# A change to a kernel

A Trainium2 kernel in Tile for eight cores. Each change is traced through the code before it is run; then its result is given, and at the end why.

## The inputs

From the reference program:

~~~python
D_MODEL = 1024
BATCH = 1
SEQ = 256
DEPTH = 2
RET_HEADS = 4
RET_QK_DIM = D_MODEL // RET_HEADS
RET_V_DIM = 2 * RET_QK_DIM
RET_QK_TOTAL = RET_HEADS * RET_QK_DIM
RET_V_TOTAL = RET_HEADS * RET_V_DIM
RET_IN_COLS = 2 * RET_QK_TOTAL + 2 * RET_V_TOTAL
RET_CHUNK = 128
ROPE_BASE = 10000.0
CONV_WIDTH = 3
D_FF = 7 * D_MODEL // 2
N_EXPERTS = 8
TOP_K = 2
NORM_EPS = 1e-6
kernel_name = "hybrid_retention_shortconv_moe"
_drawn_inputs = setup_float32
def setup_float32(seed: int = 0) -> dict:
    key = jax.random.key(0)
    ks = jax.random.split(key, 24)
    def w(k, shape, fan_in):
        return jax.random.normal(k, shape, jnp.float32) * (fan_in ** -0.5)
    def gain(k):
        return 1.0 + 0.02 * jax.random.normal(k, (D_MODEL,), jnp.float32)
    return {
        "x": jax.random.normal(ks[0], (BATCH, SEQ, D_MODEL), jnp.float32),
        "norm_mix0": gain(ks[1]),
        "ret_w_in": w(ks[2], (D_MODEL, RET_IN_COLS), D_MODEL),
        "ret_w_out": w(ks[3], (RET_V_TOTAL, D_MODEL), RET_V_TOTAL),
        "norm_ffn0": gain(ks[4]),
        "ffn_w_gate": w(ks[5], (D_MODEL, D_FF), D_MODEL),
        "ffn_w_up": w(ks[6], (D_MODEL, D_FF), D_MODEL),
        "ffn_w_down": w(ks[7], (D_FF, D_MODEL), D_FF),
        "norm_mix1": gain(ks[8]),
        "conv_w_in": w(ks[9], (D_MODEL, 3 * D_MODEL), D_MODEL),
        "conv_w": w(ks[10], (CONV_WIDTH, D_MODEL), CONV_WIDTH),
        "conv_w_out": w(ks[11], (D_MODEL, D_MODEL), D_MODEL),
        "norm_ffn1": gain(ks[12]),
        "moe_router": w(ks[13], (D_MODEL, N_EXPERTS), D_MODEL),
        "moe_w_gate": w(ks[14], (N_EXPERTS, D_MODEL, D_FF), D_MODEL),
        "moe_w_up": w(ks[15], (N_EXPERTS, D_MODEL, D_FF), D_MODEL),
        "moe_w_down": w(ks[16], (N_EXPERTS, D_FF, D_MODEL), D_FF),
        "norm_final": gain(ks[17]),
    }
def setup_float32(seed=0):
    import zlib
    import numpy as np
    out = dict(_drawn_inputs(seed))
    spreads = {}
    factors = {}
    for name, (base, spread) in spreads.items():
        noise = np.random.default_rng([zlib.crc32(name.encode()), seed]).standard_normal(out[name].shape)
        drawn = base * np.exp(spread * noise) if base else spread * noise
        out[name] = __import__('jax').numpy.asarray(drawn.astype(out[name].dtype))
    for name, factor in factors.items():
        out[name] = (out[name] * factor).astype(out[name].dtype)
    return out
def setup_inputs():
    return {k: jnp.asarray(v).astype(jnp.bfloat16) for k, v in setup_float32(0).items()}
~~~

## The kernel

This version passes the check below. Parts that the changes do not touch are left out, as marked.

~~~python
import numpy as np
import ml_dtypes
from concourse import mybir
import concourse.bass as bass
BF = mybir.dt.bfloat16
HF = mybir.dt.float16
F32 = mybir.dt.float32
I32 = mybir.dt.int32
U32 = mybir.dt.uint32
ALU = mybir.AluOpType
ACT = mybir.ActivationFunctionType
AX = mybir.AxisListType
CORES = ("core_a", "core_b", "hbm")
EPS = 1e-6
SYNC = mybir.DependencyInfo(mybir.DependencyClass.Sync, mybir.DependencyReason.DATA)
D = 1024
FF = 3584
def input_shard_spec():
    return {
        "ret_w_out": (CORES, None),
        "norm_ffn0": (CORES,),
        "ffn_w_gate": (None, CORES),
# ... lines 23 to 32 left out
def _tables():
    d = 256
    inv = 10000.0 ** (-np.arange(0, d, 2, dtype=np.float64) / d)
    ang = inv[:, None] * np.arange(256, dtype=np.float64)[None, :]
    rope = np.concatenate([np.cos(ang), np.sin(ang)], axis=1)
    lg = np.log(1.0 - 2.0 ** (-5.0 - np.arange(4, dtype=np.float64)))
    diff = np.arange(256)[None, :] - np.arange(128)[:, None]
    dec = np.where(diff[None] >= 0, np.exp(np.maximum(diff, 0)[None] * lg[:, None, None]), 0.0) / 16.0
    dec = np.repeat(dec, 2, axis=0).reshape(8 * 128, 256)
    hot = np.zeros((8, 128, 16), np.float32)
    for r in range(8):
        hot[r, :, r] = 1.0
        hot[r, :, 8] = r
    sel = np.zeros((8, 8, 128), np.float32)
    for r in range(8):
        h = r // 2
        sel[r, 2 * h:2 * h + 2] = 1.0 / 512
    bf = ml_dtypes.bfloat16
    return rope.astype(bf), dec.astype(bf), hot.reshape(8 * 128, 16), sel.reshape(64, 128).astype(bf)
def kernel(tc, ins, outs):
    nc = tc.nc
    tabs = [nc.inline_tensor(t, name=f"tab{i}") for i, t in enumerate(_tables())]
    with tc.sbuf_pool(name="persist", bufs=1) as P, tc.sbuf_pool(name="big", bufs=1) as BP:
        bufs = [
            P.tile([128, 2, 8, 128], BF, name="rX"),
            P.tile([128, 2, 8, 128], BF, name="gX"),
            P.tile([128, 8, 2, 128], BF, name="h3all"),
            P.tile([8, 256], BF, name="ssr"),
            P.tile([8, 256], F32, name="ss1"),
            P.tile([8, 256], F32, name="ss2"),
            P.tile([128, 8, 18], F32, name="lgr"),
        ]
        with tc.collective(replica_groups=[list(range(8))], shared_outs=[t[:] for t in bufs], sems=26) as cc:
            with tc.manual_schedule():
                _body(tc, ins, outs[0], cc, P, BP, bufs, tabs)
def _body(tc, ins, out, cc, P, BP, bufs, tabs):
    nc = tc.nc
    V, S, G, T, Y = nc.vector, nc.scalar, nc.gpsimd, nc.tensor, nc.sync
    x = ins["x"]
    sems = list(cc.sems)
    rX, gX, h3all, ssr, ss1, ss2, lgr = bufs
    rope_d, dec_d, hot_d, sel_d = tabs
    def quarters(t):
        v = t[:].rearrange("p a b c -> p (a b c)")
        return [v[:, q * 512:(q + 1) * 512].rearrange("p (r f) -> p r f", r=8) for q in range(4)]
    mr, fin = quarters(rX), quarters(gX)
    WGU = 16384
    E0 = 7 * WGU
    R4, R5, R6 = 4 * WGU, 5 * WGU, 6 * WGU
    place = {
        "wq": E0, "wro": E0 + 16384, "wfg": E0 + 20480, "wfd": E0 + 34816, "wci": E0 + 43008, "wco": E0 + 49152,
        "t1": R6, "t2": R6 + 2048, "gt": R6 + 4096, "sg": R6 + 6144, "qk": R6 + 8192, "diag": R6 + 10240,
        "rb0": R6 + 11264, "mask": R6 + 12288, "junk": R6 + 13312, "dec2": R6 + 15360,
        "x_sb": R5, "xT": R5 + 4096, "v": R5 + 8192, "osq": R5 + 9216, "aT": R5 + 10240, "orb": R5 + 11264,
        "rope": R5 + 12288, "dec": R5 + 13312, "sT": R5 + 13824, "orow": R5 + 14592, "xo": R5 + 15104,
        "tg": E0 + 1024, "ts": E0 + 3072, "hh": E0 + 5120, "h1g": E0, "rb1": E0 + 8192,
        "r2": E0 + 9216, "cg": E0 + 10240, "u": E0 + 11264, "yv": E0 + 12320, "yb": E0 + 13344, "yT": E0 + 14368,
        "h3s": E0 + 14880, "lgs": E0 + 15392,
        "xg": E0 + 7168, "xTo": E0 + 13344, "gfr": E0 + 47104, "hT": E0, "wd0": E0 + 16384, "wd1": E0 + 30720, "wd2": 0, "wd3": WGU, "hgf": E0 + 45056, "yt": E0 + 49152,
    }
    def sb(shape, dt, name, bufs=1, tag=None):
        if name in place:
            return BP.tile(shape, dt, name=name, offset=place[name], tag=name, bufs=bufs)
        return P.tile(shape, dt, name=name, tag=tag or name, bufs=bufs)
    def xch(dst, src, **kw):
        sem = sems.pop(0)
        inc = cc.remote_dma_broadcast_einops(dst, src, remote_sem=sem, **kw)
        cc.wait_inc(sem, inc, acquire=[dst])
    def a2a(dst, src):
        xch(dst, src, rearrange="R P S F -> S P R F")
    def ag(dst, src):
        xch(dst, src, repeat="R p f -> S p R f")
    def ag_rows(dst, src):
        xch(dst, src, repeat="R p f -> S (R p) f")
    WINDOW = 6
    queue = []
    def ld(dst, src):
        i = Y.dma_start(out=dst, in_=src)
        if len(queue) >= WINDOW:
            tc.add_manual_dep(i.ins, queue[-WINDOW].name, SYNC, reason="bounded prefetch queue")
        queue.append(i.ins)
    x_src = x[0].rearrange("(h p) d -> p h d", p=128)
    x_sb = sb([128, 2, 1024], BF, "x_sb")
    gl0 = sb([8, 128], BF, "gl0")
    gl = sb([13, 128], BF, "gl")
    for h in range(2):
        Y.dma_start(out=x_sb[:, h, :], in_=x_src[:, h, :])
    S.dma_start(out=gl0[:], in_=ins["norm_mix0"].rearrange("(k p) -> k p", p=128))
    S.dma_start(out=gl[0:8, :], in_=ins["norm_ffn1"].rearrange("(k p) -> k p", p=128))
    S.dma_start(out=gl[8:9, :], in_=ins["norm_ffn0"].rearrange("(o d) -> o d", o=1))
    S.dma_start(out=gl[9:10, :], in_=ins["norm_mix1"].rearrange("(o d) -> o d", o=1))
    S.dma_start(out=gl[10:13, :], in_=ins["conv_w"][:, :])
    pid = Y.partition_id()
    hd = pid // 2
    wq = sb([128, 8, 1024], BF, "wq")
    win = ins["ret_w_in"].rearrange("(k p) c -> p k c", p=128)
    rope = sb([128, 2, 256], BF, "rope")
    dec = sb([128, 256], BF, "dec")
    sel = sb([8, 128], BF, "sel")
    xo = sb([128, 2, 128], BF, "xo")
    wro = sb([128, 2, 1024], BF, "wro")
    wfg = sb([128, 8, 896], BF, "wfg")
    wfd = sb([112, 4, 1024], BF, "wfd")
    wci = sb([128, 8, 384], BF, "wci")
    wco = sb([128, 1024], BF, "wco")
    rtr = sb([128, 8], BF, "rtr")
    hot = sb([128, 16], F32, "hot")
    offs = [1024 + hd * 256, hd * 256, 2048 + pid * 256, 4096 + pid * 256]
    for j, o in enumerate(offs):
        for kh in range(2):
# ... lines 143 to 145 left out
        if j == 1:
            Y.dma_start(out=dec[:], in_=dec_d[bass.ds(pid * 128, 128), :])
    for e in range(2):
        Y.dma_start(out=wro[:, e, :], in_=ins["ret_w_out"][e * 128:(e + 1) * 128, :])
    Y.dma_start(out=sel[:], in_=sel_d[bass.ds(pid * 8, 8), :])
    Y.dma_start(out=xo[:], in_=x_src[:, :, bass.ds(pid * 128, 128)])
    gsrc = ins["ffn_w_gate"].rearrange("(k p) c -> p k c", p=128)
    usrc = ins["ffn_w_up"].rearrange("(k p) c -> p k c", p=128)
    for k in range(8):
        ld(wfg[:, k, 0:448], gsrc[:, k, :])
        ld(wfg[:, k, 448:896], usrc[:, k, :])
    for kk in range(4):
        for j in range(2):
            ld(wfd[:, kk, j * 512:(j + 1) * 512], ins["ffn_w_down"][kk * 112:(kk + 1) * 112, j * 512:(j + 1) * 512])
    wcs = ins["conv_w_in"].rearrange("(k p) c -> p k c", p=128)
    for j in (1, 2, 0):
        for kh in range(4):
            ld(wci[:, kh * 2:kh * 2 + 2, j * 128:(j + 1) * 128], wcs[:, kh * 2:kh * 2 + 2, bass.ds(j * 1024 + pid * 128, 128)])
    for e in range(2):
        ld(wco[:, e * 512:(e + 1) * 512], ins["conv_w_out"][:, e * 512:(e + 1) * 512])
    ld(rtr[:], ins["moe_router"][:, :])
    ld(hot[:], hot_d[bass.ds(pid * 128, 128), :])
    wgs = ins["moe_w_gate"][0].rearrange("(k p) f -> p k f", p=128)
    wus = ins["moe_w_up"][0].rearrange("(k p) f -> p k f", p=128)
    wgu = []
    def load_gu(c):
        t = BP.tile([128, 8, 2, 512], BF, name=f"wgu{c}", offset=c * WGU, tag=f"wgu{c}")
        wgu.append(t)
        for k in range(8):
            ld(t[:, k, 0, :], wgs[:, k, c * 512:(c + 1) * 512])
            ld(t[:, k, 1, :], wus[:, k, c * 512:(c + 1) * 512])
    for c in range(5):
        load_gu(c)
    ident = sb([128, 128], BF, "ident")
    identf = sb([128, 128], F32, "identf")
    ident8 = sb([128, 128], BF, "ident8")
    upper = sb([128, 128], BF, "upper")
    ones = sb([128, 128], BF, "ones")
    onesf = sb([128, 128], F32, "onesf")
# ... lines 185 to 190 left out
    G.affine_select(out=identf[:], in_=identf[:], compare_op=ALU.not_equal, fill=1.0, base=0, pattern=[[-1, 128]], channel_multiplier=1)
    V.tensor_copy(ident[:], identf[:])
    V.memset(epst[:], EPS)
    V.memset(onesf[:], 1.0)
    V.memset(ones[:], 1.0)
    V.memset(onesd[:], 1.0 / D)
    G.memset(upper[:], 0.0)
    G.affine_select(out=upper[:], in_=upper[:], compare_op=ALU.is_ge, fill=1.0, base=0, pattern=[[-1, 128]], channel_multiplier=1)
    G.iota(iota[:], pattern=[[1, 256]], base=0, channel_multiplier=0, allow_small_or_imprecise_dtypes=True)
    G.tensor_scalar(ident8[:], identf[:], 0.125, None, op0=ALU.mult)
    scr = sb([128, 1], F32, "scr")
    def rsqrt(o, i, scale=1.0):
        S.activation(o, i, ACT.Abs_reciprocal_sqrt, scale=scale, bias=epst[:])
    def preload(f):
        S.activation(scr[:], epst[:], f)
    xTo = sb([128, 256], F32, "xTo")
    xg = sb([128, 256], F32, "xg")
    h1T = sb([128, 256], F32, "h1T")
    h2T = sb([128, 256], F32, "h2T")
    h3T = sb([128, 256], F32, "h3T")
    hg = sb([128, 256], BF, "hg")
    sqT = sb([128, 256], F32, "sqT")
    ssrow = sb([1, 256], F32, "ssrow")
    rbc = sb([128, 256], F32, "rbc")
    gfin = sb([128, 1024], BF, "gfin")
    g8 = sb([128, 24], F32, "g8")
    rtg = sb([128, 8], F32, "rtg")
    with tc.psum_pool(name="pw", bufs=1) as PW:
        psa = tc.psum_pool(name="psa", bufs=7)
        PS = psa.__enter__()
        wt = PW.tile([128, 512], F32, name="wt")
        def ps():
            return PS.tile([128, 512], F32, name="ps", tag="ps")
        def psb():
            return PS.tile([128, 1024], BF, name="psb", tag="ps")
        def warm(n):
            for _ in range(n):
                T.matmul(wt[:], zer[:, 0:128], zer[:], start=True, stop=True)
# ... lines 229 to 231 left out
        ssq = sb([128, 2], F32, "ssq")
        rt = sb([128, 2], F32, "rt")
        rt2 = sb([128, 2], F32, "rt2")
        junk = sb([128, 1024], BF, "junk")
        xT = sb([128, 8, 256], BF, "xT")
        pts = [psb(), psb()]
        def xtr(h):
            for k in range(8):
                T.transpose(pts[k // 4][:, (k % 4) * 256 + h * 128:(k % 4) * 256 + h * 128 + 128], x_sb[:, h, k * 128:(k + 1) * 128], ident[:])
        xtr(0)
        S.activation(junk[:], x_sb[:, 0, :], ACT.Square, accum_out=ssq[:, 0:1])
        pg = psb()
        T.transpose(pg[:, 0:8], gl0[:], ident[0:8, 0:8])
        V.tensor_copy(g8[:, 0:8], pg[:, 0:8])
        xtr(1)
        for k in range(8):
# ... lines 248 to 250 left out
            else:
                V.tensor_scalar(xT[:, k, :], src, g8[:, k:k + 1], None, op0=ALU.mult)
        S.activation(junk[:], x_sb[:, 1, :], ACT.Square, accum_out=ssq[:, 1:2])
        rsqrt(rt[:], ssq[:], 1.0 / D)
        preload(ACT.Silu)
        diag = sb([128, 256], F32, "diag")
        G.tensor_tensor(rt2[:], rt[:], rt[:], op=ALU.mult)
        for h in range(2):
            G.tensor_scalar(diag[:, h * 128:(h + 1) * 128], identf[:], rt[:, h:h + 1], None, op0=ALU.mult)
        def proj(col, pdst, c0):
            for k in range(8):
                T.matmul(pdst[:, c0:c0 + 256], wq[:, k, col:col + 128], xT[:, k, :], start=(k == 0), stop=(k == 7))
        qk = sb([128, 2, 2, 256], BF, "qk")
        t1 = sb([128, 2, 256], F32, "t1")
        t2 = sb([128, 2, 256], F32, "t2")
        cos = rope[:, 0:1, :].to_broadcast([128, 2, 256])
        sin = rope[:, 1:2, :].to_broadcast([128, 2, 256])
        rb0 = sb([128, 256], F32, "rb0")
        mask = sb([128, 256], F32, "mask")
        dec2 = sb([128, 128], F32, "dec2")
        for w in range(2):
# ... lines 272 to 277 left out
            V.tensor_tensor(qk[:, w, 0, :], t1[:, 0, :], t2[:, 1, :], op=ALU.subtract)
            V.tensor_tensor(qk[:, w, 1, :], t1[:, 1, :], t2[:, 0, :], op=ALU.add)
        v = sb([128, 2, 256], BF, "v")
        pv_ = ps()
        for h in range(2):
            for k in range(8):
                T.matmul(pv_[:, h * 256:(h + 1) * 256], xT[:, k, h * 128:(h + 1) * 128], wq[:, k, 512:768], start=(k == 0), stop=(k == 7))
        S.copy(v[:], pv_[:].rearrange("p (a b) -> p a b", a=2))
        pr = ps()
        T.matmul(pr[:, 0:256], onesf[:], diag[:], start=True, stop=True)
        S.copy(rb0[:], pr[:, 0:256])
        G.tensor_tensor(mask[:], dec[:], rb0[:], op=ALU.mult)
        G.tensor_tensor(dec2[:], dec[:, 0:128], rb0[:, 128:256], op=ALU.mult)
        pS = ps()
        for dt in range(2):
            T.matmul(pS[:, 0:256], qk[:, 0, dt, 0:128], qk[:, 1, dt, :], start=(dt == 0), stop=(dt == 1))
        for dt in range(2):
            T.matmul(pS[:, 256:384], qk[:, 0, dt, 128:256], qk[:, 1, dt, 128:256], start=(dt == 0), stop=(dt == 1))
        sT = sb([128, 384], BF, "sT")
        V.scalar_tensor_tensor(sT[:, 0:256], pS[:, 0:256], rt2[:, 0:1], mask[:], op0=ALU.mult, op1=ALU.mult)
        V.scalar_tensor_tensor(sT[:, 256:384], pS[:, 256:384], rt2[:, 1:2], dec2[:], op0=ALU.mult, op1=ALU.mult)
        pgt = ps()
        for dt in range(2):
            proj(768 + dt * 128, pgt, dt * 256)
        gt = sb([128, 2, 256], F32, "gt")
        sg = sb([128, 2, 256], F32, "sg")
        V.tensor_tensor(gt[:], pgt[:].rearrange("p (a b) -> p a b", a=2), rb0[:].unsqueeze(1).to_broadcast([128, 2, 256]), op=ALU.mult)
        S.activation(sg[:], gt[:], ACT.Silu)
# ... lines 306 to 309 left out
        H = [slice(0, 128), slice(128, 256)]
# ... lines 311 to 327 left out
        sgo = sb([128, 2, 8, 128], BF, "sgo", tag="b4")
        orb = sb([128, 256], F32, "orb")
        def banks():
            return [ps(), ps()]
        def col(pp_, r):
            return pp_[r // 4][:, (r % 4) * 128:(r % 4 + 1) * 128]
        def v4(t):
            return t[:].rearrange("p (a b) -> p a b", a=4)
        def bc(t, h, n, parts=128):
            return t[0:parts, H[h]].unsqueeze(1).to_broadcast([parts, n, 128])
        pyo = []
# ... lines 339 to 344 left out
        ptx = psb()
# ... lines 346 to 350 left out
        S.activation(xg[:], ptx[:, 0:256], ACT.Copy, scale=g8[:, 16:17])
# ... lines 352 to 358 left out
        for c in range(5, 7):
            load_gu(c)
        warm(5)
        def psum8(h):
            p = ps()
            for r in range(8):
                T.matmul(p[:, 0:128], ident[:], rX[:, h, r, :], start=(r == 0), stop=(r == 7))
            return p
        def ssum(hT_, dst_ss, h):
            S.activation(sqT[:, H[h]], hT_[:, H[h]], ACT.Square)
            p = ps()
            T.matmul(p[0:1, 0:128], onesf[:, 0:1], sqT[:, H[h]], start=True, stop=True)
            S.copy(ssrow[:, H[h]], p[0:1, 0:128])
            ag_rows(dst_ss[:, H[h]], ssrow[:, H[h]])
        def rstd(dst, ss, h):
            p2 = ps()
            T.matmul(p2[:, 0:128], onesd[:], ss[:, H[h]], start=True, stop=True)
            rsqrt(dst[:, H[h]], p2[:, 0:128])
        def res1(h):
            p = psum8(h)
            V.scalar_tensor_tensor(hg[:, H[h]], p[:, 0:128], g8[:, 16:17], xg[:, H[h]], op0=ALU.mult, op1=ALU.add)
            ag(gX[:, h], hg[:, H[h]])
            V.tensor_tensor(h1T[:, H[h]], p[:, 0:128], xTo[:, H[h]], op=ALU.add)
        h1g = sb([128, 256], F32, "h1g")
# ... lines 383 to 386 left out
        V.tensor_scalar(h1g[:], h1T[:], g8[:, 17:18], None, op0=ALU.mult)
        warm(3)
        hh = sb([112, 2, 4, 128], HF, "hh")
        tgs = {}
        def gu(h, mm):
            pgu = ps()
            for j in range(2):
                m = mm * 2 + j
                for w in range(2):
                    c = w * 448 + m * 112
                    for k in range(8):
                        T.matmul(pgu[0:112, (j * 2 + w) * 128:(j * 2 + w + 1) * 128], wfg[:, k, c:c + 112], gX[:, h, k, :],
                                 start=(k == 0), stop=(k == 7))
            tgs[h, mm] = pgu[0:112, :].rearrange("p (j w f) -> p j w f", j=2, w=2)
        def act(h, mm):
            pv4 = tgs[h, mm]
            tg = sb([112, 2, 128], F32, "tg", bufs=2)
            ts_ = sb([112, 2, 128], F32, "ts", bufs=2)
            V.tensor_tensor(tg[:], pv4[:, :, 0, :], bc(rbc, h, 2, 112), op=ALU.mult)
            S.activation(ts_[:], tg[:], ACT.Silu)
            V.tensor_tensor(hh[:, h, mm * 2:mm * 2 + 2, :], ts_[:], pv4[:, :, 1, :], op=ALU.mult)
        sg2 = sb([128, 2, 8, 128], BF, "sg2", tag="b4")
        def evac8(dst, py):
            S.copy(dst[:, 0:4, :], v4(py[0]))
            V.tensor_copy(dst[:, 4:8, :], v4(py[1]))
        def down(h):
            py = banks()
            for r in range(8):
                for k in range(4):
                    T.matmul(col(py, r), wfd[:, k, r * 128:(r + 1) * 128], hh[:, h, k, :], start=(k == 0), stop=(k == 3))
            evac8(sg2[:, h], py)
            a2a(rX[:, h], sg2[:, h])
        def res2(h):
            p = psum8(h)
            V.tensor_tensor(h2T[:, H[h]], p[:, 0:128], rbc[:, H[h]], op=ALU.mult)
            V.scalar_tensor_tensor(hg[:, H[h]], h2T[:, H[h]], g8[:, 17:18], h1g[:, H[h]], op0=ALU.mult, op1=ALU.add)
            ag(gX[:, h], hg[:, H[h]])
            V.tensor_tensor(h2T[:, H[h]], h2T[:, H[h]], h1T[:, H[h]], op=ALU.add)
        gu(0, 0)
        rstd(rbc, ss1, 0)
        rstd(rbc, ss1, 1)
        preload(ACT.Silu)
        act(0, 0)
        gu(0, 1)
# ... lines 431 to 440 left out
        rb1 = sb([128, 256], F32, "rb1")
# ... lines 442 to 446 left out
        yT = sb([128, 256], BF, "yT")
        G.memset(u[:, 0:2], 0.0)
        sg3 = sb([128, 2, 8, 128], BF, "sg3", tag="b4")
        def conv_in(h):
            pc = ps()
            for j in (1, 2, 0):
                for k in range(8):
                    T.matmul(pc[:, j * 128:(j + 1) * 128], wci[:, k, j * 128:(j + 1) * 128], gX[:, h, k, :], start=(k == 0), stop=(k == 7))
            return pc
        def conv_mid(h, pc):
            hs = H[h]
            b0 = h * 128
            V.tensor_tensor(r2[:, hs], rb1[:, hs], rb1[:, hs], op=ALU.mult)
            V.tensor_tensor(cg[:, hs], pc[:, 128:256], r2[:, hs], op=ALU.mult)
            V.tensor_tensor(u[:, b0 + 2:b0 + 130], cg[:, hs], pc[:, 256:384], op=ALU.mult)
            V.tensor_scalar(yv[:, hs], u[:, b0 + 2:b0 + 130], g8[:, 20:21], None, op0=ALU.mult)
            V.scalar_tensor_tensor(yv[:, hs], u[:, b0 + 1:b0 + 129], g8[:, 19:20], yv[:, hs], op0=ALU.mult, op1=ALU.add)
            V.scalar_tensor_tensor(yv[:, hs], u[:, b0:b0 + 128], g8[:, 18:19], yv[:, hs], op0=ALU.mult, op1=ALU.add)
            V.tensor_tensor(yb[:, hs], pc[:, 0:128], rb1[:, hs], op=ALU.mult)
            V.tensor_tensor(yT[:, hs], yv[:, hs], yb[:, hs], op=ALU.mult)
        def conv_out(h):
            py = banks()
            for r in range(8):
                T.matmul(col(py, r), wco[:, r * 128:(r + 1) * 128], yT[:, H[h]], start=True, stop=True)
            evac8(sg3[:, h], py)
            a2a(rX[:, h], sg3[:, h])
        pcA = conv_in(0)
        rstd(rb1, ss2, 0)
# ... lines 475 to 480 left out
        rstd(rb1, ss2, 1)
# ... lines 482 to 509 left out
        psa.__exit__(None, None, None)
        psb_ = tc.psum_pool(name="psb", bufs=1, reuse_waits="tile")
        PB = psb_.__enter__()
        def ps():
            return PB.tile([128, 512], F32, name="ps", tag="ps", bufs=2)
        def psb():
            return PB.tile([128, 1024], BF, name="psb", tag="ps", bufs=2)
        dd = [PB.tile([128, 512], F32, name=f"dd{i}") for i in range(5)]
        for t in dd:
            T.matmul(t[:], zer[:, 0:128], zer[:], start=True, stop=True)
        warm(6)
        lg = sb([128, 18], F32, "lg")
# ... lines 522 to 545 left out
        pos = sb([128, 2], F32, "pos")
# ... lines 547 to 558 left out
        def dyn(ap):
            return ap.shape_from_register(sr)
# ... lines 561 to 573 left out
        wd = [sb([128, 28, 256], BF, f"wd{q}") for q in range(2)]
        hT = sb([128, 28, 256], BF, "hT")
        wds = ins["moe_w_down"][0].rearrange("(k p) d -> p k d", p=128)
        def load_wd(q):
            for k2 in range(14):
                ld(wd[q][:, k2 * 2:k2 * 2 + 2, :], wds[:, k2 * 2:k2 * 2 + 2, q * 256:(q + 1) * 256])
        gfr = sb([1, 1024], BF, "gfr")
        Y.dma_start(out=gfr[:], in_=ins["norm_final"].rearrange("(o d) -> o d", o=1))
# ... lines 582 to 626 left out
        hgf = sb([128, 2, 1024], BF, "hgf")
        sqs = sb([128, 2, 4], F32, "sqs")
        jk = sb([128, 256], BF, "jk")
        def reduce_gather(q):
            h4 = sb([128, 64], BF, "h4", bufs=2)
            with nc.allow_low_precision(reason="bf16 hidden state"):
                V.tensor_reduce(h4[:], mr[q].rearrange("p r f -> p f r"), axis=AX.X, op=ALU.add)
            ag(fin[q], h4[:])
        def post(q, eng):
            fv = fin[q].rearrange("p r (h j) -> p h r j", h=2)
            for h in range(2):
                S.activation(jk[:].rearrange("p (r j) -> p r j", r=8), fv[:, h], ACT.Square, accum_out=sqs[:, h, q:q + 1])
                eng.tensor_tensor(hgf[:, h, q * 256:(q + 1) * 256].rearrange("p (r j) -> p r j", r=8), fv[:, h],
                                  gfin[:, q * 256:(q + 1) * 256].rearrange("p (r j) -> p r j", r=8), op=ALU.mult)
        snds = {}
        def down_mm(q, ks):
            pyy = dd[3:5] if q % 2 else dd[0:2]
            for k in ks:
                for dt in range(2):
                    T.matmul(dyn(pyy[dt][:, 0:256]), wd[q][:, k, dt * 128:(dt + 1) * 128],
                             dyn(hT[:, k, :]), start=(k == 0), stop=(k == 27))
        def down_evac(q):
            pyy = dd[3:5] if q % 2 else dd[0:2]
            yt = sb([128, 2, 256], BF, "yt", bufs=2)
            S.copy(yt[:, 0, :], pyy[0][:, 0:256])
            V.tensor_copy(yt[:, 1, :], pyy[1][:, 0:256])
            return yt
        def turn(yt):
            pt = psb()
            for st in range(2):
                for dt in range(2):
                    T.transpose(pt[:, st * 256 + dt * 128:st * 256 + dt * 128 + 128], yt[:, dt, st * 128:(st + 1) * 128], ident[:])
            y = sb([128, 2, 256], BF, "y", bufs=2)
            V.tensor_copy(y[:, 0, :], pt[:, 0:256])
            S.copy(y[:, 1, :], pt[:, 256:512])
            return y
        def scatter(q, y):
            snd = sb([128, 8, 64], BF, "snd", bufs=2)
            po = ps()
            for h in range(2):
                T.matmul(po[:, h * 256:(h + 1) * 256], ident8[:], h3all[:, 2 * q:2 * q + 2, h, :], start=True, stop=False)
                for st in range(2):
                    T.matmul(po[:, h * 256:(h + 1) * 256], gs[:, st, h * 128:(h + 1) * 128], y[:, st, :], start=False, stop=(st == 1))
            sv = snd[:].rearrange("p s (h j) -> p s h j", h=2)
            for h in range(2):
                src = po[:, h * 256:(h + 1) * 256].rearrange("p (s j) -> p s j", s=8)
                if h:
                    S.copy(sv[:, :, h, :], src)
                else:
                    V.tensor_copy(sv[:, :, h, :], src)
            a2a(mr[q], snd[:])
        down_mm(0, range(28))
        yt = down_evac(0)
        for q in range(1, 4):
# ... lines 681 to 684 left out
            down_mm(q, range(20, 28))
            yt = down_evac(q)
# ... lines 687 to 690 left out
        scatter(3, turn(yt))
# ... lines 692 to 696 left out
        sf = sb([128, 2], F32, "sf")
        V.tensor_reduce(sf[:], sqs[:], axis=AX.X, op=ALU.add)
        rsqrt(sf[:], sf[:], 1.0 / D)
        V.tensor_scalar(hgf[:, 0, :], hgf[:, 0, :], sf[:, 0:1], None, op0=ALU.mult)
        Y.dma_start(out=out[0, 0:128, :], in_=hgf[:, 0, :])
        V.tensor_scalar(hgf[:, 1, :], hgf[:, 1, :], sf[:, 1:2], None, op0=ALU.mult)
        S.dma_start(out=out[0, 128:256, :], in_=hgf[:, 1, :])
        psb_.__exit__(None, None, None)
~~~

## The check

Each version is built for the chip and then run in the instruction-level simulator with its race detector on. The run must end, and the outputs must be finite and agree with the reference within bounds. A version can fail by a data race, a semaphore race, a deadlock, NaN or inf, wrong values, a read of memory that it has not written, or a refusal by the build. The simulator fills memory that was never written with NaN and refuses most reads of bytes that still belong to an earlier tile. Tile gives a tile its slot at its first write; tiles of one tag take their slots in the order in which the code first writes them, while other ready work may be reordered; a deadlock over slots is found when the kernel is built.

## Change 1, to the kernel above

~~~diff
--- before.py
+++ after.py
@@ -37,7 +37,7 @@
     rope = np.concatenate([np.cos(ang), np.sin(ang)], axis=1)
     lg = np.log(1.0 - 2.0 ** (-5.0 - np.arange(4, dtype=np.float64)))
     diff = np.arange(256)[None, :] - np.arange(128)[:, None]
-    dec = np.where(diff[None] >= 0, np.exp(np.maximum(diff, 0)[None] * lg[:, None, None]), 0.0) / 16.0
+    dec = np.where(diff[None] >= 0, np.exp(np.maximum(diff, 0)[None] * lg[:, None, None]), 0.0)
     dec = np.repeat(dec, 2, axis=0).reshape(8 * 128, 256)
     hot = np.zeros((8, 128, 16), np.float32)
     for r in range(8):
@@ -48,14 +48,14 @@
         h = r // 2
         sel[r, 2 * h:2 * h + 2] = 1.0 / 512
     bf = ml_dtypes.bfloat16
-    return rope.astype(bf), dec.astype(bf), hot.reshape(8 * 128, 16), sel.reshape(64, 128).astype(bf)
+    return rope.astype(np.float16), dec.astype(np.float16), hot.reshape(8 * 128, 16), sel.reshape(64, 128).astype(bf)
 def kernel(tc, ins, outs):
     nc = tc.nc
     tabs = [nc.inline_tensor(t, name=f"tab{i}") for i, t in enumerate(_tables())]
     with tc.sbuf_pool(name="persist", bufs=1) as P, tc.sbuf_pool(name="big", bufs=1) as BP:
         bufs = [
-            P.tile([128, 2, 8, 128], BF, name="rX"),
-            P.tile([128, 2, 8, 128], BF, name="gX"),
+            P.tile([128, 2, 8, 128], HF, name="rX"),
+            P.tile([128, 2, 8, 128], HF, name="gX"),
             P.tile([128, 8, 2, 128], BF, name="h3all"),
             P.tile([8, 256], BF, name="ssr"),
             P.tile([8, 256], F32, name="ss1"),
@@ -73,7 +73,7 @@
     rX, gX, h3all, ssr, ss1, ss2, lgr = bufs
     rope_d, dec_d, hot_d, sel_d = tabs
     def quarters(t):
-        v = t[:].rearrange("p a b c -> p (a b c)")
+        v = t[:].rearrange("p a b c -> p (a b c)").bitcast(BF)
         return [v[:, q * 512:(q + 1) * 512].rearrange("p (r f) -> p r f", r=8) for q in range(4)]
     mr, fin = quarters(rX), quarters(gX)
     WGU = 16384
@@ -81,14 +81,14 @@
     R4, R5, R6 = 4 * WGU, 5 * WGU, 6 * WGU
     place = {
         "wq": E0, "wro": E0 + 16384, "wfg": E0 + 20480, "wfd": E0 + 34816, "wci": E0 + 43008, "wco": E0 + 49152,
-        "t1": R6, "t2": R6 + 2048, "gt": R6 + 4096, "sg": R6 + 6144, "qk": R6 + 8192, "diag": R6 + 10240,
-        "rb0": R6 + 11264, "mask": R6 + 12288, "junk": R6 + 13312, "dec2": R6 + 15360,
+        "t1": R6, "t2": R6 + 2048, "xn": R4, "sg": R6 + 6144, "qk": R6 + 8192, "diag": R6 + 10240,
+        "junk": R6 + 13312,
         "x_sb": R5, "xT": R5 + 4096, "v": R5 + 8192, "osq": R5 + 9216, "aT": R5 + 10240, "orb": R5 + 11264,
         "rope": R5 + 12288, "dec": R5 + 13312, "sT": R5 + 13824, "orow": R5 + 14592, "xo": R5 + 15104,
-        "tg": E0 + 1024, "ts": E0 + 3072, "hh": E0 + 5120, "h1g": E0, "rb1": E0 + 8192,
+        "tg": E0 + 1024, "ts": E0 + 3072, "hh": E0 + 5120, "rg1": E0, "inv1": E0 + 7168, "rb1": E0 + 8192,
         "r2": E0 + 9216, "cg": E0 + 10240, "u": E0 + 11264, "yv": E0 + 12320, "yb": E0 + 13344, "yT": E0 + 14368,
         "h3s": E0 + 14880, "lgs": E0 + 15392,
-        "xg": E0 + 7168, "xTo": E0 + 13344, "gfr": E0 + 47104, "hT": E0, "wd0": E0 + 16384, "wd1": E0 + 30720, "wd2": 0, "wd3": WGU, "hgf": E0 + 45056, "yt": E0 + 49152,
+        "xTo": E0 + 13344, "rg0": R6 + 4096, "inv0": R6 + 5120, "f1": R6 + 12288, "rtmp": E0 + 15488, "gfr": E0 + 47104, "hT": E0, "wd0": E0 + 16384, "wd1": E0 + 30720, "wd2": 0, "wd3": WGU, "hgf": E0 + 45056, "yt": E0 + 49152,
     }
     def sb(shape, dt, name, bufs=1, tag=None):
         if name in place:
@@ -104,12 +104,11 @@
         xch(dst, src, repeat="R p f -> S p R f")
     def ag_rows(dst, src):
         xch(dst, src, repeat="R p f -> S (R p) f")
-    WINDOW = 6
     queue = []
-    def ld(dst, src):
+    def ld(dst, src, w=6):
         i = Y.dma_start(out=dst, in_=src)
-        if len(queue) >= WINDOW:
-            tc.add_manual_dep(i.ins, queue[-WINDOW].name, SYNC, reason="bounded prefetch queue")
+        if len(queue) >= w:
+            tc.add_manual_dep(i.ins, queue[-w].name, SYNC, reason="bounded prefetch queue")
         queue.append(i.ins)
     x_src = x[0].rearrange("(h p) d -> p h d", p=128)
     x_sb = sb([128, 2, 1024], BF, "x_sb")
@@ -122,15 +121,16 @@
     S.dma_start(out=gl[8:9, :], in_=ins["norm_ffn0"].rearrange("(o d) -> o d", o=1))
     S.dma_start(out=gl[9:10, :], in_=ins["norm_mix1"].rearrange("(o d) -> o d", o=1))
     S.dma_start(out=gl[10:13, :], in_=ins["conv_w"][:, :])
+    wro = sb([128, 2, 1024], BF, "wro")
+    Y.dma_start(out=wro[:, 0, :], in_=ins["ret_w_out"][0:128, :])
     pid = Y.partition_id()
     hd = pid // 2
     wq = sb([128, 8, 1024], BF, "wq")
     win = ins["ret_w_in"].rearrange("(k p) c -> p k c", p=128)
-    rope = sb([128, 2, 256], BF, "rope")
-    dec = sb([128, 256], BF, "dec")
+    rope = sb([128, 2, 256], HF, "rope")
+    dec = sb([128, 256], HF, "dec")
     sel = sb([8, 128], BF, "sel")
     xo = sb([128, 2, 128], BF, "xo")
-    wro = sb([128, 2, 1024], BF, "wro")
     wfg = sb([128, 8, 896], BF, "wfg")
     wfd = sb([112, 4, 1024], BF, "wfd")
     wci = sb([128, 8, 384], BF, "wci")
@@ -145,24 +145,22 @@
             Y.dma_start(out=rope[:], in_=rope_d[:, :].rearrange("p (a b) -> p a b", a=2))
         if j == 1:
             Y.dma_start(out=dec[:], in_=dec_d[bass.ds(pid * 128, 128), :])
-    for e in range(2):
-        Y.dma_start(out=wro[:, e, :], in_=ins["ret_w_out"][e * 128:(e + 1) * 128, :])
+    Y.dma_start(out=wro[:, 1, :], in_=ins["ret_w_out"][128:256, :])
     Y.dma_start(out=sel[:], in_=sel_d[bass.ds(pid * 8, 8), :])
     Y.dma_start(out=xo[:], in_=x_src[:, :, bass.ds(pid * 128, 128)])
     gsrc = ins["ffn_w_gate"].rearrange("(k p) c -> p k c", p=128)
     usrc = ins["ffn_w_up"].rearrange("(k p) c -> p k c", p=128)
-    for k in range(8):
-        ld(wfg[:, k, 0:448], gsrc[:, k, :])
-        ld(wfg[:, k, 448:896], usrc[:, k, :])
+    for k in range(0, 8, 2):
+        ld(wfg[:, k:k + 2, 0:448], gsrc[:, k:k + 2, :], 4)
+        ld(wfg[:, k:k + 2, 448:896], usrc[:, k:k + 2, :], 4)
     for kk in range(4):
-        for j in range(2):
-            ld(wfd[:, kk, j * 512:(j + 1) * 512], ins["ffn_w_down"][kk * 112:(kk + 1) * 112, j * 512:(j + 1) * 512])
+        ld(wfd[:, kk, :], ins["ffn_w_down"][kk * 112:(kk + 1) * 112, :], 4)
     wcs = ins["conv_w_in"].rearrange("(k p) c -> p k c", p=128)
     for j in (1, 2, 0):
-        for kh in range(4):
-            ld(wci[:, kh * 2:kh * 2 + 2, j * 128:(j + 1) * 128], wcs[:, kh * 2:kh * 2 + 2, bass.ds(j * 1024 + pid * 128, 128)])
+        for kh in range(2):
+            ld(wci[:, kh * 4:kh * 4 + 4, j * 128:(j + 1) * 128], wcs[:, kh * 4:kh * 4 + 4, bass.ds(j * 1024 + pid * 128, 128)], 4)
     for e in range(2):
-        ld(wco[:, e * 512:(e + 1) * 512], ins["conv_w_out"][:, e * 512:(e + 1) * 512])
+        ld(wco[:, e * 512:(e + 1) * 512], ins["conv_w_out"][:, e * 512:(e + 1) * 512], 4)
     ld(rtr[:], ins["moe_router"][:, :])
     ld(hot[:], hot_d[bass.ds(pid * 128, 128), :])
     wgs = ins["moe_w_gate"][0].rearrange("(k p) f -> p k f", p=128)
@@ -174,10 +172,11 @@
         for k in range(8):
             ld(t[:, k, 0, :], wgs[:, k, c * 512:(c + 1) * 512])
             ld(t[:, k, 1, :], wus[:, k, c * 512:(c + 1) * 512])
-    for c in range(5):
+    for c in range(4):
         load_gu(c)
     ident = sb([128, 128], BF, "ident")
     identf = sb([128, 128], F32, "identf")
+    identh = sb([128, 128], HF, "identh")
     ident8 = sb([128, 128], BF, "ident8")
     upper = sb([128, 128], BF, "upper")
     ones = sb([128, 128], BF, "ones")
@@ -190,6 +189,7 @@
     G.memset(identf[:], 0.0)
     G.affine_select(out=identf[:], in_=identf[:], compare_op=ALU.not_equal, fill=1.0, base=0, pattern=[[-1, 128]], channel_multiplier=1)
     V.tensor_copy(ident[:], identf[:])
+    V.tensor_copy(identh[:], identf[:])
     V.memset(epst[:], EPS)
     V.memset(onesf[:], 1.0)
     V.memset(ones[:], 1.0)
@@ -204,11 +204,10 @@
     def preload(f):
         S.activation(scr[:], epst[:], f)
     xTo = sb([128, 256], F32, "xTo")
-    xg = sb([128, 256], F32, "xg")
     h1T = sb([128, 256], F32, "h1T")
     h2T = sb([128, 256], F32, "h2T")
     h3T = sb([128, 256], F32, "h3T")
-    hg = sb([128, 256], BF, "hg")
+    hg = sb([128, 256], HF, "hg")
     sqT = sb([128, 256], F32, "sqT")
     ssrow = sb([1, 256], F32, "ssrow")
     rbc = sb([128, 256], F32, "rbc")
@@ -231,43 +230,45 @@
             T.matmul(t[:], zer[:, 0:128], zer[:], start=True, stop=True)
         ssq = sb([128, 2], F32, "ssq")
         rt = sb([128, 2], F32, "rt")
-        rt2 = sb([128, 2], F32, "rt2")
+        inv = sb([128, 2], F32, "inv")
         junk = sb([128, 1024], BF, "junk")
-        xT = sb([128, 8, 256], BF, "xT")
-        pts = [psb(), psb()]
-        def xtr(h):
+        xn = sb([128, 2, 1024], HF, "xn")
+        xT = sb([128, 8, 256], HF, "xT")
+        def psh():
+            return PS.tile([128, 1024], HF, name="psh", tag="ps")
+        preload(ACT.Abs_reciprocal_sqrt)
+        pts = [psh(), psh()]
+        for h in range(2):
+            S.activation(junk[:], x_sb[:, h, :], ACT.Square, accum_out=ssq[:, h:h + 1])
+            rsqrt(rt[:, h:h + 1], ssq[:, h:h + 1], 1.0 / D)
+            V.tensor_scalar(xn[:, h, :], x_sb[:, h, :], rt[:, h:h + 1], None, op0=ALU.mult)
             for k in range(8):
-                T.transpose(pts[k // 4][:, (k % 4) * 256 + h * 128:(k % 4) * 256 + h * 128 + 128], x_sb[:, h, k * 128:(k + 1) * 128], ident[:])
-        xtr(0)
-        S.activation(junk[:], x_sb[:, 0, :], ACT.Square, accum_out=ssq[:, 0:1])
-        pg = psb()
-        T.transpose(pg[:, 0:8], gl0[:], ident[0:8, 0:8])
-        V.tensor_copy(g8[:, 0:8], pg[:, 0:8])
-        xtr(1)
+                T.transpose(pts[k // 4][:, (k % 4) * 256 + h * 128:(k % 4) * 256 + h * 128 + 128], xn[:, h, k * 128:(k + 1) * 128], identh[:])
+            if h == 0:
+                pg = psb()
+                T.transpose(pg[:, 0:8], gl0[:], ident[0:8, 0:8])
+                V.tensor_copy(g8[:, 0:8], pg[:, 0:8])
+        preload(ACT.Silu)
         for k in range(8):
             src = pts[k // 4][:, (k % 4) * 256:(k % 4 + 1) * 256]
             if k % 2:
                 S.activation(xT[:, k, :], src, ACT.Copy, scale=g8[:, k:k + 1])
             else:
                 V.tensor_scalar(xT[:, k, :], src, g8[:, k:k + 1], None, op0=ALU.mult)
-        S.activation(junk[:], x_sb[:, 1, :], ACT.Square, accum_out=ssq[:, 1:2])
-        rsqrt(rt[:], ssq[:], 1.0 / D)
-        preload(ACT.Silu)
-        diag = sb([128, 256], F32, "diag")
-        G.tensor_tensor(rt2[:], rt[:], rt[:], op=ALU.mult)
-        for h in range(2):
-            G.tensor_scalar(diag[:, h * 128:(h + 1) * 128], identf[:], rt[:, h:h + 1], None, op0=ALU.mult)
+        diag = sb([128, 2, 256], F32, "diag")
+        G.tensor_scalar(inv[:], ssq[:], 1.0 / D, EPS, op0=ALU.mult, op1=ALU.add)
+        G.tensor_tensor(inv[:], inv[:], rt[:], op=ALU.mult)
+        for h in range(2):
+            G.tensor_scalar(diag[:, 0, h * 128:(h + 1) * 128], identf[:], rt[:, h:h + 1], None, op0=ALU.mult)
+            G.tensor_scalar(diag[:, 1, h * 128:(h + 1) * 128], identf[:], inv[:, h:h + 1], None, op0=ALU.mult)
         def proj(col, pdst, c0):
             for k in range(8):
                 T.matmul(pdst[:, c0:c0 + 256], wq[:, k, col:col + 128], xT[:, k, :], start=(k == 0), stop=(k == 7))
-        qk = sb([128, 2, 2, 256], BF, "qk")
+        qk = sb([128, 2, 2, 256], HF, "qk")
         t1 = sb([128, 2, 256], F32, "t1")
         t2 = sb([128, 2, 256], F32, "t2")
         cos = rope[:, 0:1, :].to_broadcast([128, 2, 256])
         sin = rope[:, 1:2, :].to_broadcast([128, 2, 256])
-        rb0 = sb([128, 256], F32, "rb0")
-        mask = sb([128, 256], F32, "mask")
-        dec2 = sb([128, 128], F32, "dec2")
         for w in range(2):
             pq = ps()
             for dt in range(2):
@@ -277,32 +278,25 @@
             V.tensor_tensor(t2[:], pv, sin, op=ALU.mult)
             V.tensor_tensor(qk[:, w, 0, :], t1[:, 0, :], t2[:, 1, :], op=ALU.subtract)
             V.tensor_tensor(qk[:, w, 1, :], t1[:, 1, :], t2[:, 0, :], op=ALU.add)
-        v = sb([128, 2, 256], BF, "v")
+        v = sb([128, 2, 256], HF, "v")
         pv_ = ps()
         for h in range(2):
             for k in range(8):
                 T.matmul(pv_[:, h * 256:(h + 1) * 256], xT[:, k, h * 128:(h + 1) * 128], wq[:, k, 512:768], start=(k == 0), stop=(k == 7))
         S.copy(v[:], pv_[:].rearrange("p (a b) -> p a b", a=2))
-        pr = ps()
-        T.matmul(pr[:, 0:256], onesf[:], diag[:], start=True, stop=True)
-        S.copy(rb0[:], pr[:, 0:256])
-        G.tensor_tensor(mask[:], dec[:], rb0[:], op=ALU.mult)
-        G.tensor_tensor(dec2[:], dec[:, 0:128], rb0[:, 128:256], op=ALU.mult)
         pS = ps()
         for dt in range(2):
             T.matmul(pS[:, 0:256], qk[:, 0, dt, 0:128], qk[:, 1, dt, :], start=(dt == 0), stop=(dt == 1))
         for dt in range(2):
             T.matmul(pS[:, 256:384], qk[:, 0, dt, 128:256], qk[:, 1, dt, 128:256], start=(dt == 0), stop=(dt == 1))
-        sT = sb([128, 384], BF, "sT")
-        V.scalar_tensor_tensor(sT[:, 0:256], pS[:, 0:256], rt2[:, 0:1], mask[:], op0=ALU.mult, op1=ALU.mult)
-        V.scalar_tensor_tensor(sT[:, 256:384], pS[:, 256:384], rt2[:, 1:2], dec2[:], op0=ALU.mult, op1=ALU.mult)
+        sT = sb([128, 384], HF, "sT")
+        V.scalar_tensor_tensor(sT[:, 0:256], pS[:, 0:256], 1.0 / 16, dec[:], op0=ALU.mult, op1=ALU.mult)
+        V.scalar_tensor_tensor(sT[:, 256:384], pS[:, 256:384], 1.0 / 16, dec[:, 0:128], op0=ALU.mult, op1=ALU.mult)
         pgt = ps()
         for dt in range(2):
             proj(768 + dt * 128, pgt, dt * 256)
-        gt = sb([128, 2, 256], F32, "gt")
         sg = sb([128, 2, 256], F32, "sg")
-        V.tensor_tensor(gt[:], pgt[:].rearrange("p (a b) -> p a b", a=2), rb0[:].unsqueeze(1).to_broadcast([128, 2, 256]), op=ALU.mult)
-        S.activation(sg[:], gt[:], ACT.Silu)
+        S.activation(sg[:], pgt[:].rearrange("p (a b) -> p a b", a=2), ACT.Silu)
         osq = sb([128, 2, 256], BF, "osq")
         aT = sb([128, 2, 256], HF, "aT")
         orow = sb([1, 256], BF, "orow")
@@ -325,7 +319,7 @@
             T.matmul(pss[0:1, 0:256], ones[:, 0:1], osq[:, e, :], start=(e == 0), stop=(e == 1))
         V.tensor_copy(orow[:], pss[0:1, 0:256])
         ag_rows(ssr[:], orow[:])
-        sgo = sb([128, 2, 8, 128], BF, "sgo", tag="b4")
+        sgo = sb([128, 2, 8, 128], HF, "sgo", tag="b4")
         orb = sb([128, 256], F32, "orb")
         def banks():
             return [ps(), ps()]
@@ -348,7 +342,12 @@
         T.transpose(ptx[:, 256:269], gl[:], ident[0:13, 0:13])
         V.tensor_copy(g8[:, 8:21], ptx[:, 256:269])
         S.copy(xTo[:], ptx[:, 0:256])
-        S.activation(xg[:], ptx[:, 0:256], ACT.Copy, scale=g8[:, 16:17])
+        pr = ps()
+        T.matmul(pr[:], onesf[:], diag[:].rearrange("p a b -> p (a b)"), start=True, stop=True)
+        rg0 = sb([128, 256], F32, "rg0")
+        inv0 = sb([128, 256], F32, "inv0")
+        S.activation(rg0[:], pr[:, 0:256], ACT.Copy, scale=g8[:, 16:17])
+        S.copy(inv0[:], pr[:, 256:512])
         prb = ps()
         T.matmul(prb[:, 0:256], sel[:], ssr[:], start=True, stop=True)
         rsqrt(orb[:], prb[:, 0:256])
@@ -356,13 +355,13 @@
             for b in range(2):
                 V.tensor_tensor(sgo[:, h, b * 4:b * 4 + 4, :], v4(pyo[h][b]), bc(orb, h, 4), op=ALU.mult)
             a2a(rX[:, h], sgo[:, h])
-        for c in range(5, 7):
+        for c in range(4, 6):
             load_gu(c)
         warm(5)
         def psum8(h):
             p = ps()
             for r in range(8):
-                T.matmul(p[:, 0:128], ident[:], rX[:, h, r, :], start=(r == 0), stop=(r == 7))
+                T.matmul(p[:, 0:128], identh[:], rX[:, h, r, :], start=(r == 0), stop=(r == 7))
             return p
         def ssum(hT_, dst_ss, h):
             S.activation(sqT[:, H[h]], hT_[:, H[h]], ACT.Square)
@@ -370,21 +369,25 @@
             T.matmul(p[0:1, 0:128], onesf[:, 0:1], sqT[:, H[h]], start=True, stop=True)
             S.copy(ssrow[:, H[h]], p[0:1, 0:128])
             ag_rows(dst_ss[:, H[h]], ssrow[:, H[h]])
-        def rstd(dst, ss, h):
+        def rstd(ss, h, scale, prev, r=None):
             p2 = ps()
             T.matmul(p2[:, 0:128], onesd[:], ss[:, H[h]], start=True, stop=True)
-            rsqrt(dst[:, H[h]], p2[:, 0:128])
+            rr = r if r is not None else sb([128, 256], F32, "rtmp")
+            rsqrt(rr[:, H[h]], p2[:, 0:128])
+            V.tensor_tensor(scale[:, H[h]], rr[:, H[h]], prev[:, H[h]], op=ALU.mult)
+            return p2
         def res1(h):
             p = psum8(h)
-            V.scalar_tensor_tensor(hg[:, H[h]], p[:, 0:128], g8[:, 16:17], xg[:, H[h]], op0=ALU.mult, op1=ALU.add)
+            V.tensor_tensor(h1T[:, H[h]], p[:, 0:128], xTo[:, H[h]], op=ALU.add)
+            V.tensor_tensor(hg[:, H[h]], h1T[:, H[h]], rg0[:, H[h]], op=ALU.mult)
             ag(gX[:, h], hg[:, H[h]])
-            V.tensor_tensor(h1T[:, H[h]], p[:, 0:128], xTo[:, H[h]], op=ALU.add)
-        h1g = sb([128, 256], F32, "h1g")
+        rg1 = sb([128, 256], F32, "rg1")
+        inv1 = sb([128, 256], F32, "inv1")
+        f1 = sb([128, 256], F32, "f1")
         res1(0)
         res1(1)
         ssum(h1T, ss1, 0)
         ssum(h1T, ss1, 1)
-        V.tensor_scalar(h1g[:], h1T[:], g8[:, 17:18], None, op0=ALU.mult)
         warm(3)
         hh = sb([112, 2, 4, 128], HF, "hh")
         tgs = {}
@@ -400,12 +403,12 @@
             tgs[h, mm] = pgu[0:112, :].rearrange("p (j w f) -> p j w f", j=2, w=2)
         def act(h, mm):
             pv4 = tgs[h, mm]
-            tg = sb([112, 2, 128], F32, "tg", bufs=2)
+            tg = sb([112, 2, 2, 128], F32, "tg")
             ts_ = sb([112, 2, 128], F32, "ts", bufs=2)
-            V.tensor_tensor(tg[:], pv4[:, :, 0, :], bc(rbc, h, 2, 112), op=ALU.mult)
-            S.activation(ts_[:], tg[:], ACT.Silu)
-            V.tensor_tensor(hh[:, h, mm * 2:mm * 2 + 2, :], ts_[:], pv4[:, :, 1, :], op=ALU.mult)
-        sg2 = sb([128, 2, 8, 128], BF, "sg2", tag="b4")
+            V.tensor_tensor(tg[:].rearrange("p j w f -> p (j w) f"), pv4.rearrange("p j w f -> p (j w) f"), bc(f1, h, 4, 112), op=ALU.mult)
+            S.activation(ts_[:], tg[:, :, 0, :], ACT.Silu)
+            V.tensor_tensor(hh[:, h, mm * 2:mm * 2 + 2, :], ts_[:], tg[:, :, 1, :], op=ALU.mult)
+        sg2 = sb([128, 2, 8, 128], HF, "sg2", tag="b4")
         def evac8(dst, py):
             S.copy(dst[:, 0:4, :], v4(py[0]))
             V.tensor_copy(dst[:, 4:8, :], v4(py[1]))
@@ -418,15 +421,16 @@
             a2a(rX[:, h], sg2[:, h])
         def res2(h):
             p = psum8(h)
-            V.tensor_tensor(h2T[:, H[h]], p[:, 0:128], rbc[:, H[h]], op=ALU.mult)
-            V.scalar_tensor_tensor(hg[:, H[h]], h2T[:, H[h]], g8[:, 17:18], h1g[:, H[h]], op0=ALU.mult, op1=ALU.add)
+            V.tensor_tensor(h2T[:, H[h]], p[:, 0:128], h1T[:, H[h]], op=ALU.add)
+            V.tensor_tensor(hg[:, H[h]], h2T[:, H[h]], rg1[:, H[h]], op=ALU.mult)
             ag(gX[:, h], hg[:, H[h]])
-            V.tensor_tensor(h2T[:, H[h]], h2T[:, H[h]], h1T[:, H[h]], op=ALU.add)
         gu(0, 0)
-        rstd(rbc, ss1, 0)
-        rstd(rbc, ss1, 1)
+        p2s = [rstd(ss1, h, f1, inv0, rbc) for h in range(2)]
         preload(ACT.Silu)
         act(0, 0)
+        for h in range(2):
+            V.scalar_tensor_tensor(inv1[:, H[h]], p2s[h][:, 0:128], EPS, rbc[:, H[h]], op0=ALU.add, op1=ALU.mult)
+        V.tensor_scalar(rg1[:], rbc[:], g8[:, 17:18], None, op0=ALU.mult)
         gu(0, 1)
         act(0, 1)
         gu(1, 0)
@@ -438,15 +442,16 @@
         res2(0)
         down(1)
         ssum(h2T, ss2, 0)
+        load_gu(6)
         rb1 = sb([128, 256], F32, "rb1")
         r2 = sb([128, 256], F32, "r2")
         cg = sb([128, 256], F32, "cg")
         u = sb([128, 258], F32, "u")
         yv = sb([128, 256], F32, "yv")
         yb = sb([128, 256], F32, "yb")
-        yT = sb([128, 256], BF, "yT")
+        yT = sb([128, 256], HF, "yT")
         G.memset(u[:, 0:2], 0.0)
-        sg3 = sb([128, 2, 8, 128], BF, "sg3", tag="b4")
+        sg3 = sb([128, 2, 8, 128], HF, "sg3", tag="b4")
         def conv_in(h):
             pc = ps()
             for j in (1, 2, 0):
@@ -471,14 +476,14 @@
             evac8(sg3[:, h], py)
             a2a(rX[:, h], sg3[:, h])
         pcA = conv_in(0)
-        rstd(rb1, ss2, 0)
+        rstd(ss2, 0, rb1, inv1)
         conv_mid(0, pcA)
         res2(1)
         conv_out(0)
         ssum(h2T, ss2, 1)
         warm(4)
         pcB = conv_in(1)
-        rstd(rb1, ss2, 1)
+        rstd(ss2, 1, rb1, inv1)
         conv_mid(1, pcB)
         warm(4)
         conv_out(1)
@@ -517,7 +522,6 @@
         dd = [PB.tile([128, 512], F32, name=f"dd{i}") for i in range(5)]
         for t in dd:
             T.matmul(t[:], zer[:, 0:128], zer[:], start=True, stop=True)
-        warm(6)
         lg = sb([128, 18], F32, "lg")
         V.tensor_reduce(lg[:], lgr[:].rearrange("p r c -> p c r"), axis=AX.X, op=ALU.add)
         lgv = lg[:].rearrange("p (h c) -> p h c", h=2)
@@ -543,6 +547,7 @@
         T.matmul(pp[:, 4:5], ones[:], mkb[:, 1:2], start=False, stop=True, skip_group_check=True)
         T.matmul(pp[:, 0:2], upper[:], mkb[:], start=True, stop=False, skip_group_check=True)
         T.matmul(pp[:, 1:2], ones[:], mkb[:, 0:1], start=False, stop=True, skip_group_check=True)
+        warm(2)
         pos = sb([128, 2], F32, "pos")
         cnt = sb([128, 1], I32, "cnt")
         mrs = sb([128, 2], F32, "mrs")
@@ -571,6 +576,7 @@
                     S.activation(xs[:, k, :], px[:, j * 256:(j + 1) * 256], ACT.Copy, scale=g8[:, 8 + k:9 + k])
                 else:
                     V.tensor_scalar(xs[:, k, :], px[:, j * 256:(j + 1) * 256], g8[:, 8 + k:9 + k], None, op0=ALU.mult)
+        warm(4)
         wd = [sb([128, 28, 256], BF, f"wd{q}") for q in range(2)]
         hT = sb([128, 28, 256], BF, "hT")
         wds = ins["moe_w_down"][0].rearrange("(k p) d -> p k d", p=128)
@@ -682,12 +688,12 @@
             y = turn(yt)
             down_mm(q, range(10, 20))
             scatter(q - 1, y)
-            down_mm(q, range(20, 28))
-            yt = down_evac(q)
             if q >= 2:
                 reduce_gather(q - 2)
             if q >= 3:
                 post(q - 3, V)
+            down_mm(q, range(20, 28))
+            yt = down_evac(q)
         scatter(3, turn(yt))
         reduce_gather(2)
         post(1, V)
@@ -697,8 +703,9 @@
         sf = sb([128, 2], F32, "sf")
         V.tensor_reduce(sf[:], sqs[:], axis=AX.X, op=ALU.add)
         rsqrt(sf[:], sf[:], 1.0 / D)
-        V.tensor_scalar(hgf[:, 0, :], hgf[:, 0, :], sf[:, 0:1], None, op0=ALU.mult)
-        Y.dma_start(out=out[0, 0:128, :], in_=hgf[:, 0, :])
-        V.tensor_scalar(hgf[:, 1, :], hgf[:, 1, :], sf[:, 1:2], None, op0=ALU.mult)
-        S.dma_start(out=out[0, 128:256, :], in_=hgf[:, 1, :])
+        for h in range(2):
+            for j in range(2):
+                js = slice(j * 512, (j + 1) * 512)
+                V.tensor_scalar(hgf[:, h, js], hgf[:, h, js], sf[:, h:h + 1], None, op0=ALU.mult)
+                (Y if j == 0 else S).dma_start(out=out[0, h * 128:(h + 1) * 128, js], in_=hgf[:, h, js])
         psb_.__exit__(None, None, None)
~~~

### Trace

1. Hunks in order.
 - `_tables`: `dec` loses `/ 16.0`; rope and dec become fp16.
 - rX and gX become HF; `quarters` adds `.bitcast(BF)`.
 - `place`: xn at R4; rg0, inv0, f1 in R6; rg1, inv1, rtmp in E0; gt, rb0, mask, dec2, xg and h1g go.
 - `ld` gets window `w`; wro half 0 moves up; wfg, wfd and wci loads merge.
 - `load_gu` splits into 0–3, 4–5 and 6; identh is new.
 - Front: x is normalised before the transpose; diag is doubled; qk, v, sT, xT are HF.
 - The silu input is raw; `pr` moves after `ptx`; rg0 and inv0 are made there.
 - `rstd`, `res1`, `act`, `res2` are rewritten; f1, inv1, rg1 are new.
 - Warm counts, the order in the down loop and the output DMAs change.

2. Does the new algebra give the same function? Before, sT carried rt_k², rt_q and 1/16. Now xT holds x·rt·g, so q, k and v each carry their own rt, and `1.0 / 16` with a dec without 1/16 restores the factor. The gate was pgt·rb0; now its xT already has rt. Equal.

3. The FFN norm: `hg = h1T * rg0`, with rg0 = rt0·g16. `inv = (ssq/D + EPS) * rt` is 1/rt0. `pr` sums diag columns with ones, so columns 0–255 broadcast rt and 256–511 broadcast inv. f1 = rbc·inv0 = r1/rt0, so gu·f1 = W(h1·g·r1). Both gate and up are scaled in `tg`, so `res2` correctly drops the rbc multiply.

4. The conv norm: rg1 = rbc·g17 and inv1 = (p2 + EPS)·rbc = 1/r1. `rb1 = rsqrt(ss2)·inv1`. `conv_mid` uses rb1² on the product of two projections and rb1 on the third. Each projection carries r1, so the result is right. p2 is the mean because `onesd` is 1/D.

5. Are new bytes written before they are read? g8[:,16] is written by `V.tensor_copy(g8[:, 8:21]...)` before the rg0 activation. inv1's two halves are both written by the loop after `act(0, 0)`, ahead of the first `rstd(ss2, 0, rb1, inv1)`. rg1 reads all of rbc; both halves come from the two `rstd` calls. rtmp is written and read only in H[h]. `scr` and epst: epst is set by V before the added preload. No unwritten read.

6. Do placed tiles overlap while alive? In R6: t2 ends at 4096, rg0 4096–5120, inv0 5120–6144, sg 6144–8192, qk 8192–10240, diag [2,256] F32 is 2048 bytes so 10240–12288, f1 12288–13312, junk 13312–15360. Disjoint.
 In E0: rg1 0–1024, tg (2·2·128·4 = 2048, one buffer) 1024–3072, ts 2×1024 to 5120, hh 2048 to 7168, inv1 7168–8192, rb1 8192–9216. These lie in wq, last read by the gate projection long before.

7. rtmp is 15488–16512 in E0, crossing 16384. There lie the first 128 bytes of wro and later of wd0. wro's use is the retention output product, whose lines are left out, but pyo is consumed by sgo before `res1`; rtmp is first written in the conv phase. wd0 loads follow the routing code, after rtmp's last multiply. h3s ends at 15392, and lgs with 18 floats would end at 15464. The pool's release order covers both crossings.

8. Can the deferred weights land on live bytes? xn occupies R4 and is read only by the transposes; `range(4)` keeps wgu4 out until the later `range(4, 6)`. R6 holds rg0 to res1, inv0 to the rstd pair, f1 to the last `act`. `load_gu(6)` is written after `down(1)`, which needs hh of half 1, so all of these readers come earlier. `wgu` is still appended 0 to 6 in order. The bounded wait in `ld` names only earlier DMAs: with w=4 the fifth call depends on the first; the first four add none.

9. PSUM slots: seven with tag ps, plus wt. The xn transposes take two and pg one. At the tight place, pyo holds 4, then ptx, pr, prb make 7. The tile before them, pss, is emptied by `V.tensor_copy(orow...)` before the gather. ptx is emptied by V and S, pr by S, none behind prb's consumer. psum8 of `res1(0)` takes a slot already freed by then. No cycle.
 In the FFN, pgu(0,0) and two p2 tiles are live; `act(0, 0)` frees the first, then two scalar_tensor_tensor instructions free the others. Six later tiles do not need them before that. S and V both read p2's bank, and Tile orders that same-bank pair.

10. Operand legality. The psh transpose takes fp16 in, fp16 identity and fp16 out, 1024×2 = 2048 bytes, one bank; the Trainium skill's PSUM page says transposes write the input dtype uncast, in aligned pairs for even unit-step runs, which 128-column runs meet. wq BF with xT HF mixes two 16-bit types, as wfd BF with hh HF does; the F32 pair onesf/diag has N=512, one bank. inv1's scalar_tensor_tensor has one PSUM tensor, one SBUF tensor. The G instructions touch ssq, rt, inv, diag and identf, all SBUF. The tg input merges j and w, strides 256 and 128 elements, into one dim of 4, matching `bc(f1, h, 4, 112)`.

11. Exchanges: sgo, sg2, sg3 and hg are HF like rX and gX; snd and h4 are BF like the bitcast quarters. A row of 2·8·128 elements keeps its 2-byte width, so the quarter offsets are unchanged. Does any left-out line send BF into rX or gX? The visible senders are all converted; the left-out ones cannot be judged.

12. The down loop: `reduce_gather(q-2)` and `post(q-3)` now precede `down_mm(q, range(20, 28))`. The order of exchanges stays scatter(q-1), gather(q-2), so `sems.pop(0)` agrees. V may stall on remote mr[q-2], but each peer sent that in its trip q-1, before its own such wait. At q=3, post(0) needs fin[0], sent in trip 2 by all. No circle; `down_evac` only starts later.

13. The range of fp16: dec falls to about (31/32)^255 ≈ 3e-4; normalised activations and residual sums are of order 1 to tens. inv0 and inv1 stay F32. No overflow, and precision improves on bf16. Output: two halves by two 512-column slices cover all 1024 columns, each DMA after its multiply.

14. Weighing: the riskiest new access is f1/rg0/inv0 in R6 under wgu6, closed by `load_gu(6)` standing after `down(1)`. Next is the bitcast view in remote transfers, where widths match. Nothing traced leads to a failure; the forecast is a pass.

Verdict before the run: it passes the check (chance of passing: 83 in 100).

### Result

The version passed the check.

## Why change 1 passed

A near version deadlocked:

~~~text
concourse.bass_interp.DeadlockException: Deadlock detected!
Tile wgu6_559 (needed by I-560, InstDMACopy from kernel.py::109) is waiting for a slot of tag 'wgu6' (without tag= or offset=, a tile's tag is its name) of pool 'big' (bufs=1); live tiles on the bytes of that tag's free slots: inv0_511.
If tiles on the same bytes must be live at the same time, give one of them other bytes, for example with offset= or a larger ring window.
Core 0, ins I-561, InstDMACopy from kernel.py::109 deadlocked waiting for instruction I-560, InstDMACopy from kernel.py::109 to start in instruction I-561
[cut]
~~~

From that version to this one:

~~~diff
--- before.py
+++ after.py
@@ -356,5 +356,5 @@
                 V.tensor_tensor(sgo[:, h, b * 4:b * 4 + 4, :], v4(pyo[h][b]), bc(orb, h, 4), op=ALU.mult)
             a2a(rX[:, h], sgo[:, h])
-        for c in range(4, 7):
+        for c in range(4, 6):
             load_gu(c)
         warm(5)
@@ -443,4 +443,5 @@
         down(1)
         ssum(h2T, ss2, 0)
+        load_gu(6)
         rb1 = sb([128, 256], F32, "rb1")
         r2 = sb([128, 256], F32, "r2")
~~~

The place most easily broken is R6. `load_gu` puts `wgu6` at 6 * WGU, the same bytes as R6, where change 1 now keeps `rg0`, `inv0` and `f1`. These live well past the retention part: `rg0` is read in `res1`, `inv0` in `rstd(ss1, h, f1, inv0, rbc)`, and `f1` in every `act`.

The kernel is built under `tc.manual_schedule()`, so the Sync queue likely keeps the order in which the code writes its loads. The near version wrote `for c in range(4, 7)`, so `wgu6` asked for its slot before `res1` and the `rstd` pair had been written. The message says that `wgu6` waits on bytes where `inv0` is live, and names a second `InstDMACopy` stuck behind the first. What else stood behind them is cut. In the code, the instruction of `rstd` that reads `inv0` is also the first write of `f1`, whose bytes in R6 lie under `wgu6` and are asked for after it; that likely closed the circle.

The passing version writes `range(4, 6)` there and `load_gu(6)` after `down(1)` and `ssum(h2T, ss2, 0)`. By then every reader of `rg0`, `inv0` and `f1` is written, so their releases precede the request. `wgu4` and `wgu5` stay early because R4 and R5 hold only front-part tiles. The rule, that one slot's bytes serve one live tile, comes from the message.

The trace in hindsight. The forecast was right. Step 8 decided it: it names `inv0` and the readers that `load_gu(6)` follows, and step 14 ranks that access first. Step 9 is false in "six later tiles do not need them before that": with seven slots, pgu(0,0) and two p2 tiles leave four, so only four later tiles fit before a release; the reads of p2 are written ahead of `gu(0, 1)`, so the point still closes. Step 12's "`down_evac` only starts later" is harmless. Steps 7 and 11 rest partly on left-out lines, for the retention output product and unseen senders. The pass settles the fp16 exchanges and the rtmp crossing in the simulator; the chip is not run.

To carry over. When a change keeps small tiles alive longer in bytes that a later weight load reuses, check that the load is written after the last reader of each such tile.
